# A change to a kernel

A Trainium2 kernel in raw Bass. Each change is traced through the code before it is run; then its result is given, and at the end why.

## The inputs

From the reference program:

~~~python
D_MODEL = 1024
BATCH = 1
SEQ = 512
DEPTH = 2
DEC_BATCH = 8
DEC_SEQ = 4
PAST_LEN = 1024
PAGE_SIZE = 128
N_BRANCH = 4
D_BR = D_MODEL // N_BRANCH
HEAD_DIM = 64
N_HEADS = D_BR // HEAD_DIM
CONV_W = 3
POOL_WINDOWS = (2, 4, 8, 16)
POOL_GROUP = D_BR // len(POOL_WINDOWS)
POOL_CTX = max(POOL_WINDOWS) - 1
RANK_W = D_MODEL // 16
RANK_A = D_MODEL // 16
RANK_G = D_MODEL // 8
D_CONV_IN = 3 * D_BR
D_RWKV_IN = 3 * D_BR + RANK_W + RANK_A + RANK_G
D_POOL_IN = D_BR
D_SB_IN = 3 * D_BR
D_IN = D_CONV_IN + D_RWKV_IN + D_POOL_IN + D_SB_IN
IN_SPLITS = (D_CONV_IN, D_CONV_IN + D_RWKV_IN, D_CONV_IN + D_RWKV_IN + D_POOL_IN)
RWKV_SPLITS = (D_BR, 2 * D_BR, 3 * D_BR, 3 * D_BR + RANK_W, 3 * D_BR + RANK_W + RANK_A)
D_FF = ((8 * D_MODEL // 3 + 127) // 128) * 128
N_MOD = 9
SB_BLOCK = 128
SB_BIAS_INIT = -8.0
EPS = 1e-6
LNX_EPS = 64e-5
kernel_name = 'hybrid_conv_rwkv7_pool_stickbreak_step'
~~~

The reference program's inputs, by name, type and shape:

~~~text
x_prompt: float32 [1, 512, 1024]
x_sample: float32 [8, 4, 1024]
c_prompt: float32 [1, 1024]
c_sample: float32 [8, 1024]
cache_k: float32 [2, 80, 128, 4, 64]
cache_v: float32 [2, 80, 128, 4, 64]
page_table: int32 [8, 8]
state_conv: float32 [2, 8, 2, 256]
state_shift: float32 [2, 8, 1024]
state_wkv: float32 [2, 8, 4, 64, 64]
state_pool: float32 [2, 8, 15, 256]
ada_w: float32 [2, 1024, 9216]
ada_b: float32 [2, 9216]
norm_g: float32 [2, 3, 1024]
w_ffn_up: float32 [2, 2, 1024, 5632]
w_ffn_down: float32 [2, 2, 2816, 1024]
w_in: float32 [2, 1024, 2816]
conv_w: float32 [2, 3, 256]
rwkv_mu: float32 [2, 1024]
rwkv_w0: float32 [2, 256]
rwkv_w2: float32 [2, 64, 256]
rwkv_a0: float32 [2, 256]
rwkv_a2: float32 [2, 64, 256]
rwkv_g2: float32 [2, 128, 256]
rwkv_k_k: float32 [2, 256]
rwkv_k_a: float32 [2, 256]
rwkv_r_k: float32 [2, 256]
rwkv_lnx_g: float32 [2, 256]
rwkv_lnx_b: float32 [2, 256]
pool_w: float32 [2, 4, 64, 64]
pool_scale: float32 [2, 256]
q_norm_g: float32 [2, 64]
k_norm_g: float32 [2, 64]
sb_bias: float32 [2, 4]
w_gate: float32 [2, 4, 1024, 1024]
w_branch: float32 [2, 4, 256, 1024]
w_out: float32 [2, 1024, 1024]
~~~

## The kernel

This version passes the check below. Parts that the changes do not touch are left out, as marked.

~~~python
from contextlib import ExitStack
import numpy as np
import concourse.bass as bass
from concourse import mybir
F32 = mybir.dt.float32
I32 = mybir.dt.int32
ALU = mybir.AluOpType
ACT = mybir.ActivationFunctionType
P = 128
D_MODEL, DEPTH = 1024, 2
KT = D_MODEL // P
TP, NSEQ, TD = 512, 8, 4
TS = NSEQ * TD
T = TP + TS
HALF = T // 2
# ... lines 16 to 95 left out
SPLIT = (2, 10)
PLAIN_FILLS = FILLS - 4 * (SPLIT[1] - SPLIT[0])
SPLIT_PE = {"B00": 1, "B11": 2, "B10": 3}
SPLIT_ACT = {n: i + 1 for i, n in enumerate(("first", "g11", "g22", "g21", "g12"))}
SPLIT_DVE = {n: i + 1 for i, n in enumerate(("U2", "U3", "m11", "c22", "c21", "m22", "c12", "m21", "m12"))}
def plain_fill(f):
    return f if f < 4 * SPLIT[0] else f - 4 * (SPLIT[1] - SPLIT[0])
# ... lines 103 to 115 left out
    before = [(a, b, c) for a in range(DEPTH) for b in range(2) for c in range(1, PAIRS + 1)
              if (a, b, c) < (l, f, r) and chunk_of(a, b, c) is not None]
# ... lines 118 to 121 left out
    before = [1 for a in range(DEPTH) for b in range(3) if (a, b) < (l, n) and norm_chunk(a, b) is not None]
# ... lines 123 to 146 left out
           ("gate", 24, 2 * FILLS), ("gate_b", 8, 8), ("out", 4, 4),
           ("up1", FT, FT), ("down1", DOWN, DOWN)] for l in range(DEPTH)]
UNIT0, UNITS = {}, 0
for _n, _k in (("up0", SINGLE), ("down0", DOWN), ("gate_b", 4), ("out", 4), ("up1", SINGLE), ("down1", DOWN)):
    UNIT0[_n] = UNITS
    UNITS += _k
LOAD0, PART0 = [{} for _ in range(DEPTH)], [{} for _ in range(DEPTH)]
LOADS = PARTS = 0
for _l in range(DEPTH):
    for _n, _k, _m in STAGES[_l]:
        LOAD0[_l][_n], PART0[_l][_n] = LOADS, PARTS
        LOADS, PARTS = LOADS + _k, PARTS + _m
TURNS_AT = {("in", 4): (0,), ("in", 8): (1, 2), ("in", 9): (3,), ("in", 10): (4,), ("gate", 0): (5,),
            ("gate", 1): (6,), ("gate", 2): (7,)}
def load_number(l, stage, i):
    return LOAD0[l][stage] + i
def unit_of(stage, i):
    return UNIT0[stage] + i
def in_half(n):
    j, c, hf = n // 4, n // 2 % 2, n % 2
    return (j, c, hf) if j else (j, hf, c)
def last_part(l, stage, n):
    if stage == "in":
        k = 4 * n + 4
    elif stage == "gate":
        k = n // 2 * 8 + 7 + n % 2
# ... lines 173 to 179 stand in the diff
    def upto(self, layer, n):
        return layer * (self.per_layer * self.unit) + (n * self.unit + self.credit)
def build(nc, xT, cT, cst_d, lp_d, pages_d, w_ada, w_up, w_down, w_in, w_gate, w_branch, w_out,
          cache_d, o_y, o_k, o_v, o_conv, o_shift, o_wkv, o_pool):
    ctx = ExitStack()
    with ctx:
        def sb(name, shape, dt=F32):
            return ctx.enter_context(nc.sbuf_tensor(name, shape, dt))
        def signal(name, per_layer, credit=0, unit=1):
            return Signal(ctx.enter_context(nc.semaphore(name)), per_layer, credit, unit)
        x = sb("x", [P, KT, T])
        u = sb("u", [P, KT, T])
        proj = sb("proj", [P, NIN, T])
        y = sb("y", [P, KT, T])
        ring = sb("ring", [P, R, PANEL])
        masked_room = sb("masked_room", [P, 16 * P])
        cst = sb("cst", [P, NCST])
        lp = sb("lp", [P, NLP])
        mod = sb("mod", [P, 72, 9])
        mod_a = sb("mod_a", [P, 24, 9])
        csil = sb("csil", [P, KT, 32])
        stage_out = sb("stage_out", [P, 2 * 18 + 8 * 9 + 2 * 9 * CTX])
        pages = sb("pages", [1, NSEQ * NPAGE], I32)
        ws = sb("ws", [P, 10760])
        hid, merged = proj, proj
        so_conv = stage_out[:, 0:36].rearrange("p (f n) -> p f n", f=2)
# ... lines 206 to 288 left out
        split_first, split_second = (masked_room[:, 1024 + HALF * i:1024 + HALF * i + HALF] for i in (1, 2))
        split_third, split_gate = sig_d[:, 0, :], sig_d[:, 1, :]
# ... lines 291 to 337 left out
        ps = ctx.enter_context(nc.psum_tensor("ps", [P, 8, 512], F32))
# ... lines 339 to 344 left out
                v = stage_out[:, 0:HALF] if i == 3 else rtail[:, HALF * i:HALF * i + HALF]
                return v.rearrange("p (k n) -> p k n", k=2)
            n = 3 * (t - 1) + (0, 1, None, 2)[i]
            v = proj[:, 20 + n // 2, HALF * (n % 2):HALF * (n % 2) + HALF] if n < 4 else \
                u[:, n - 4, HALF:T] if n < 8 else last_inner[:, :]
            return v.rearrange("p (k n) -> p k n", k=2)
        def hid_sum(c, i, k):
            if c == 0 and (i, k) == (3, 3):
                return rs[:, 0:HALF]
            return hid_sums[c][:, HID_ROOM[4 * i + k] if c == 0 else 4 * i + k, :]
        def gate_sum(i, k):
            return rs[:, 0:HALF] if (i, k) == (3, 3) else hid_sums[0][:, 4 * i + k, :]
        def out_sum(i, k):
            return hid_sums[2][:, 4 * (0, 2, 3, 1)[i] + k, :]
        def split_tok(i, k):
            if i < 2:
                return split_t12[:, i, k, :]
            if i == 2:
                return split_t3[:, k, :]
            return split_t4a[:, k, :] if k < 3 else split_t4b
        def split_sums(l, g):
            gate, room = (load_number(l, "gate", 2 * g + i) % R for i in range(2))
            a21 = ring[:, gate, 0:4 * 256].rearrange("p (k m) -> p k m", k=4)[:, :, P:256]
            s1, s2, s4 = (ring[:, room, 512 * i:512 * i + 512].rearrange("p (k m) -> p k m", k=4) for i in (1, 2, 3))
            return s1, s2, a21, s4
        def split_act(engine, l, g, name):
# ... lines 371 to 376 stand in the diff
            engine.wait_ge(part.sem, part.upto(0, PART0[l]["gate"] + 8 * g + k))
        def seven_bank(d, p, j):
            return (7 * p + j + (7, 2, 7)[d]) % 8
        def pair_pe(engine, l, f, r, name):
            engine.wait_ge(pr_pe.sem, pr_pe.upto(l, (f * PAIRS + r - 1) * len(PAIR_PE) + PAIR_PE[name]))
        def pair_act(engine, l, f, r, name):
            engine.wait_ge(pr_act.sem, pr_act.upto(l, (f * PAIRS + r - 1) * len(PAIR_ACT) + PAIR_ACT[name]))
        def pair_dve(engine, l, f, r, name):
            engine.wait_ge(pr_dve.sem, pr_dve.upto(l, (f * PAIRS + r - 1) * len(PAIR_DVE) + PAIR_DVE[name]))
        def pair_sums(engine, l, f, r, name):
            engine.wait_ge(pr_pool.sem, pr_pool.upto(l, pair_pool(f, r, name)))
        def panel_wait(engine, l, stage, i):
            n = load_number(l, stage, i)
            engine.wait_ge(loaded[n % R].sem, loaded[n % R].upto(0, n // R + 1))
            return n % R
        def slot(h):
            return 2 * (h % 2) + h // 2
        def gate_bank(f):
            return 6 if f == 5 else 4
        def squares(k):
            return sq[:, 0, :] if k == 0 else sq[:, 1, :] if k % 2 else gt[:, 0, :]
        def pair(b):
            return ps[:, 2 * b:2 * b + 2, 0:HALF]
        def halves(v):
            return v.rearrange("p (a n) -> p a n", a=2)
# ... lines 402 to 406 left out
        def settled(bank=None):
            if bank is None:
                nc.vector.memset(pause_col(), 0.0)
            else:
                nc.tensor.matmul(ps[:, bank, 0:1], cst[:, ONES:ONES + P], cst[:, 0:1], start=True, stop=True)
# ... lines 412 to 449 left out
        sq_done = signal("squares", 24)
        sq_sum = signal("squares_added", 3 * 5)
        sum_done = signal("square_sums", 3)
        rt_done = signal("roots", 4)
        un_done = signal("normed", 32)
        up_done = signal("u_prompt", 32)
        us_done = signal("u_sample", 3)
        t_sums = signal("token_sums", 2 * 4)
        h_sums = signal("hidden_sums", 2 * 13)
        w_sums = signal("weight_sums", UNITS * 4)
        wi_pe = signal("block_products", UNITS * 7)
        dn_act = signal("seven_scalar", 3 * 4)
        dn_dve = signal("seven_vector", 3 * 4 * 7)
        g_sums = signal("gate_token_sums", 5)
        o_sums = signal("merged_sums", 4)
        branch_pe = signal("last_branch_products", 4)
        gb_act = signal("last_gate_scalar", 4 * 5)
        gb_dve = signal("last_gate_vector", 4 * 5)
        wi_act = signal("up_scalar", 2 * SINGLE * 3)
        wi_dve = signal("up_vector", 2 * SINGLE * 6)
        h_done = signal("hidden", 2 * FT, credit=2)
        x_done = signal("x_tiles", 24, credit=2)
        in_done = signal("proj_halves", 44)
        merge_done = signal("merged", 8)
        fill_gate = signal("half_gates", PLAIN_FILLS, credit=1)
        fill_sum = signal("half_merged", PLAIN_FILLS, credit=1)
# ... lines 476 to 481 stand in the diff
        kn_ready = signal("k_normed", 1)
        wkv_ready = signal("wkv_ready", 1)
        mix_done = signal("mix_done", 1, credit=1)
        pool_in = signal("pool_in", 1)
        pool_pe = signal("pool_products", 1)
        pool_out = signal("pool_out", 1)
        qk_sq = signal("qk_squares", 2)
        qk_sum = signal("qk_sums", 2)
        qk_ms = signal("qk_logs", 2)
        qk_rt = signal("qk_roots", 1)
        qk_turned = signal("qk_rows_exchanged", 4, unit=16)
        vt_pe = signal("v_turned", 1)
        vt_act = signal("v_tokens", 1)
        qp_done = signal("q_padded", 1)
        cache_used = signal("cache_used", 32 + 4, credit=4)
        at_pe = signal("att_products", 4 * 3)
        at_dve = signal("att_vector", 4 * 3)
        at_act = signal("att_scalar", 4 * 3)
        run_done = signal("key_block_sums", 4 * 2)
        se_pe = signal("sample_products", 4)
        se_dve = signal("sample_vector", 6)
        se_act = signal("sample_scalar", 3)
        RW_PE, RW_DVE, RW_ACT = 10 + 2 * 3 + 1, 8 + 2 * 2 + 1, 6 + 2
        rp_pe = signal("rwkv_pre_products", 4)
        rp_dve = signal("rwkv_pre_vector", 6)
        rp_act = signal("rwkv_pre_scalar", 8)
# ... lines 508 to 516 left out
        vec = signal("vector_chain", VEC_LINKS)
        act_own = signal("scalar_chain", ACT_LINKS)
        block = ctx.enter_context(nc.Block())
        def page_number(engine, n, pg):
            odd, hf, s = n // 8 % 2, n // 4 % 2, n % 4
            at_ = (2 * s + odd) * NPAGE + (NPAGE - 1 - (4 * hf + pg))
            return engine.value_load(pages[0:1, at_:at_ + 1], min_val=0, max_val=NPHYS - 1)
# ... lines 524 to 629 left out
        def _(pool):
            pool.dma_start(pages[:, :], pages_d).then_inc(pages_loaded.sem, 16)
            pool.wait_ge(pages_loaded.sem, 16)
            for l in range(DEPTH):
# ... lines 634 to 641 left out
                def block_sums(stage, place, unit, n):
# ... lines 643 to 651 left out
                    nc.gpsimd.tensor_tensor(sums[:, 0], a21, a22, ALU.add).then_inc(w_sums.sem, 1)
# ... lines 653 to 661 left out
                def first_pair_sums(f, r):
                    for a, (a11, a12, a21, a22) in enumerate(pair_blocks(f, r)):
                        nc.gpsimd.tensor_tensor(pair_s1[:, a], a21, a22, ALU.add).then_inc(pr_pool.sem, 1)
                def inner_sums(f, r, name, to, top, low):
                    nc.gpsimd.tensor_tensor(to[0], low[:, 0:2], low[:, 2:4], ALU.add).then_inc(pr_pool.sem, 1)
# ... lines 667 to 753 left out
                    pool.wait_ge(sp_sums.sem, sp_sums.upto(l, 2))
                    nc.gpsimd.tensor_tensor(split_t4a, b21[:, 0:3], split_t12[:, 1, 0:3], ALU.subtract).then_inc(sp_sums.sem, 1)
                    nc.gpsimd.tensor_tensor(split_t4b, b21[:, 3], split_t12[:, 1, 3], ALU.subtract).then_inc(sp_sums.sem, 1)
                    pool.wait_ge(rp_pe.sem, rp_pe.upto(l, 2))
                    pool.wait_ge(rp_dve.sem, rp_dve.upto(l, 1))
                    nc.gpsimd.tensor_tensor(split_t3, b22, b12, ALU.subtract).then_inc(sp_sums.sem, 1)
                def split_weight_sums(g):
                    s = panel_wait(pool, l, "gate", 2 * g)
                    panel_wait(pool, l, "gate", 2 * g + 1)
                    w = ring[:, s, :].rearrange("p (k m) -> p k m", k=KT)
                    a11, a12, a21, a22 = w[:, 0:4, 0:P], w[:, 4:8, 0:P], w[:, 0:4, P:256], w[:, 4:8, P:256]
                    s1, s2, s3, s4 = split_sums(l, g)
                    done = 4 * (g - SPLIT[0])
                    nc.gpsimd.tensor_tensor(s1, a21, a22, ALU.add).then_inc(sp_weights.sem, 1)
                    pool.wait_ge(sp_weights.sem, sp_weights.upto(l, done + 1))
                    nc.gpsimd.tensor_tensor(s2, s1, a11, ALU.subtract).then_inc(sp_weights.sem, 1)
                    nc.gpsimd.tensor_tensor(s3, a11, a21, ALU.subtract).then_inc(sp_weights.sem, 1)
                    pool.wait_ge(sp_weights.sem, sp_weights.upto(l, done + 2))
                    nc.gpsimd.tensor_tensor(s4, a12, s2, ALU.subtract).then_inc(sp_weights.sem, 1)
                weight_sums(0)
                pool.wait_ge(x_done.sem, x_done.upto(l, 8))
                cache_loads(0, 4)
                for to, at, ready in ((k_turned, P_K, kn_ready), (q_turned, P_Q, qp_done)):
                    pool.wait_ge(ready.sem, ready.upto(l, 1))
                    for a in (0, HD):
                        pool.dma_start(to[a:a + HD, :, :], proj[HD - a:P - a, at:at + 2, 0:TP])\
# ... lines 780 to 787 stand in the diff
                for p in range(4):
                    block_sums("out", p, unit_of("out", p), 4)
                weight_sums(1)
        @block.tensor
        def _(pe_):
            def mm(out, lhsT, rhs, start=True, stop=True, skip=False):
                return nc.tensor.matmul(out, lhsT, rhs, start=start, stop=stop, skip_group_check=skip)
            def cmat(at, n=P, rows=P):
                return cst[0:rows, at:at + n]
            def tile(b, w, c0, rhs, k0=0, nk=KT, ks=256, first=True, last=True):
                for k in range(nk):
                    for hf in range(2):
                        m = mm(ps[:, 2 * b + hf, 0:HALF], w[:, k * ks + c0:k * ks + c0 + P],
                               rhs[:, k0 + k, hf * HALF:hf * HALF + HALF],
                               start=first and k == 0, stop=last and k == nk - 1)
                return m
            def keep_clock(n, bank):
                for _ in range(n):
                    mm(ps[:, bank, 0:MASKS], cmat(ONES), cst[:, 0:MASKS])
            def panel(l, stage, i):
                return panel_wait(pe_, l, stage, i)
            def sum_squares(l, n):
                if n:
                    pe_.wait_ge(dn_act.sem, dn_act.upto(l, 4 * n))
                elif l:
                    pe_.wait_ge(dn_act.sem, dn_act.upto(l, 0))
                for step, k in enumerate((0, 6, 7)):
# ... lines 815 to 818 left out
                    for hf in range(2):
                        m = mm(ps[:, SUM_BANK[n] + hf, 0:HALF], cmat(ONES), squares(k)[:, hf * HALF:hf * HALF + HALF],
# ... lines 821 to 824 left out
            def modulation(l, w, n, done, bank=6):
# ... lines 826 to 828 left out
                for kk in range(2):
                    for j in range(4):
                        m = mm(ps[32 * j:32 * j + 32, bank, 0:256], csil[:, 2 * kp + kk, :],
# ... lines 832 to 854 left out
            def ffn(l, f):
# ... lines 856 to 873 left out
                def pair(r):
                    rooms = [load_number(l, f"up{f}", 2 * r + a) % R for a in range(2)]
                    def plain(bank, w, v, first, done):
                        for k in range(4):
                            m = mm(ps[:, bank, 0:HALF], w(k), v(k), start=first and k == 0, stop=k == 3, skip=True)
# ... lines 879 to 883 left out
                    def inner(bank, at, w, v, first=True):
                        for k in range(2):
                            m = mm(ps[:, bank, QUARTER * at:QUARTER * at + QUARTER], w(k), v(k),
# ... lines 887 to 965 left out
                def product(bank, w, v, first, frees=False, u0=None):
                    for k in range(4):
                        if u0 is not None:
                            wait_u(l, 2 * f, u0 + k + 1)
                        m = mm(ps[:, bank, 0:HALF], w(k), v(k), start=first and k == 0, stop=k == 3, skip=True)
# ... lines 971 to 1092 left out
            def last_gates(l, fill):
                def product(bank, w, v, first, frees=False):
                    for k in range(4):
                        m = mm(ps[:, bank, 0:HALF], w(k), v(k), start=first and k == 0, stop=k == 3, skip=True)
# ... lines 1097 to 1144 left out
            for l in range(DEPTH):
# ... lines 1146 to 1150 left out
                def halves_in(a, b):
                    for n in range(a, b):
                        j, c, hf = in_half(n)
# ... lines 1154 to 1160 left out
                        for k in range(KT):
                            if n == 0:
                                wait_u(l, 1, k + 1)
                            m = mm(ps[:, 4 + n % 2, 0:HALF], ring[:, load_number(l, "in", j) % R,
                                                                       k * 256 + c * P:k * 256 + c * P + P],
                                   u[:, k, hf * HALF:hf * HALF + HALF], start=k == 0, stop=k == KT - 1)
# ... lines 1167 to 1191 left out
                def fill(f, a=0, b=10):
                    g, c, hf = f // 4, f // 2 % 2, f % 2
                    slots = [load_number(l, "gate", 2 * g + i) % R for i in range(2)]
                    cols = slice(hf * HALF, hf * HALF + HALF)
                    for j in range(a, b):
                        gate = j < KT
                        if j in (0, KT) and f % 4 == 0:
                            panel(l, "gate", 2 * g + j // KT)
                        if j == 0:
                            if f == 4 * SPLIT[1]:
                                split_act(pe_, l, SPLIT[1] - 1, "g11")
                            pe_.wait_ge(fill_gate.sem, fill_gate.upto(l, plain_fill(f) - (f == 5)))
                        if j == KT:
                            if f == 4 * SPLIT[1]:
                                split_dve(pe_, l, SPLIT[1] - 1, "m12")
                            pe_.wait_ge(fill_sum.sem, fill_sum.upto(l, plain_fill(f)))
                        k = j if gate else j - KT
                        m = mm(ps[:, gate_bank(f) if gate else 5, 0:HALF],
                               ring[:, slots[not gate], k * 256 + c * P:k * 256 + c * P + P],
                               (u if gate else y)[:, k if gate else BRANCH_ROWS[f // 16] + k, cols],
                               start=k == 0, stop=j in (KT - 1, KT + 1))
                        if j in (KT - 1, KT + 1):
# ... lines 1214 to 1217 left out
                def split_fill(g, n):
                    gate, branch = (load_number(l, "gate", 2 * g + i) % R for i in range(2))
                    s1, s2, s3, s4 = split_sums(l, g)
                    ready = 4 * (g - SPLIT[0])
                    first = g == SPLIT[0]
# ... lines 1223 to 1230 left out
                    def product(bank, w, v, start):
                        for k in range(4):
                            m = mm(ps[:, bank, 0:HALF], w(k), v(k), start=start and k == 0, stop=k == 3, skip=True)
                        m.then_inc(part.sem, 1)
                    def branch_half(bank, c, hf):
                        for k in range(2):
                            m = mm(ps[:, bank, 0:HALF], ring[:, branch, k * 256 + c * P:k * 256 + c * P + P],
                                   y[:, BRANCH_ROWS[g // 4] + k, hf * HALF:hf * HALF + HALF], start=k == 0, stop=k == 1)
                        return m
                    if n == 0:
                        panel(l, "gate", 2 * g)
                        if first:
                            pe_.wait_ge(fill_gate.sem, fill_gate.upto(l, 4 * SPLIT[0]))
# ... lines 1244 to 1246 left out
                    elif n == 1:
                        pe_.wait_ge(sp_weights.sem, sp_weights.upto(l, ready + 2))
                        pe_.wait_ge(sp_sums.sem, sp_sums.upto(l, 2))
                        if not first:
                            split_dve(pe_, l, g - 1, "m21")
# ... lines 1252 to 1255 left out
                    elif n == 3:
                        pe_.wait_ge(sp_weights.sem, sp_weights.upto(l, ready + 3))
                        pe_.wait_ge(sp_sums.sem, sp_sums.upto(l, 5))
                        split_dve(pe_, l, g, "U2")
                        product(6, weights(s3), sums(2), False)
                        panel(l, "gate", 2 * g + 1)
                        if first:
                            pe_.wait_ge(fill_sum.sem, fill_sum.upto(l, 4 * SPLIT[0]))
                        else:
                            split_dve(pe_, l, g - 1, "m12")
                        branch_half(5, 0, 0).then_inc(sp_branch.sem, 1)
                    elif n == 4:
                        if not first:
                            split_dve(pe_, l, g - 1, "c12")
                        product(7, weights(s1), sums(0), True)
                    elif n == 5:
                        split_dve(pe_, l, g, "U3")
                        product(6, raw(4, P), sums(3), False)
                        split_dve(pe_, l, g, "m11")
                        branch_half(5, 1, 1).then_inc(sp_branch.sem, 1)
                    elif n == 6:
                        pe_.wait_ge(sp_weights.sem, sp_weights.upto(l, ready + 4))
                        split_dve(pe_, l, g, "c22")
                        product(7, weights(s4), tok(4, HALF), False)
                    else:
                        split_dve(pe_, l, g, "c21")
                        branch_half(6, 1, 0).then_inc(sp_branch.sem, 1)
                        split_dve(pe_, l, g, "m22")
# ... lines 1284 to 1299 left out
                def cache_scores(turn):
                    odd, hf = turn // 2, turn % 2
                    for j in range(4):
                        pe_.wait_ge(cache_loaded[j].sem, cache_loaded[j].upto(l, 4 * (turn + 1)))
                    for f2 in range(2):
                        for j in range(4):
                            m = mm(ps[group(j), 6 + hf, :], qs[:, 2 * odd + f2, group(j)],
# ... lines 1307 to 1315 left out
                def cache_values(turn):
                    odd, hf = turn // 2, turn % 2
                    for j in range(4):
                        pe_.wait_ge(cache_loaded[j].sem, cache_loaded[j].upto(l, 16 + 4 * (turn + 1)))
                    for pg in range(4):
                        for j in range(4):
                            m = mm(ps[group(j), 6, odd * 256:odd * 256 + 256], keyT[:, 4 * hf + pg, group(j)],
# ... lines 1323 to 1393 left out
                def low_rank(b, rows, ft):
                    for hf in range(2):
                        c = slice(hf * HALF, hf * HALF + HALF)
                        m = mm(ps[:, 2 * b + hf, 0:HALF], lp[rows, W2A2 + ft * P:W2A2 + ft * P + P], xt2[rows, 0, c])
# ... lines 1398 to 1456 left out
                for tt in range(NTT):
                    def piece(k):
                        split_fill(SPLIT[0] + 2 * tt + k // 8, k % 8)
# ... lines 1460 to 1467 left out
                    for bank, at, v in ((2, 0, Bp), (2, 2 * P, Kp), (3, 0, stmp)):
                        for c in range(2):
                            m = nc.tensor.transpose(ps[:, bank, at + c * P:at + c * P + P], v[:, c, :], cmat(IDENT))
# ... lines 1471 to 1570 left out
                split_dve(pe_, l, SPLIT[1] - 1, "c12")
# ... lines 1572 to 1628 left out
        def _(act):
            own = [0]
            def link(layer, ins):
                own[0] += 1
                ins.then_inc(act_own.sem, 1)
                act.wait_ge(act_own.sem, act_own.upto(layer, own[0]))
# ... lines 1635 to 1638 left out
            def copy_modulation(l, chunk, done, number, bank=6):
                act.wait_ge(done.sem, done.upto(0, number))
                act.wait_ge(mod_pe.sem, mod_pe.upto(l, chunk))
                f(turned_mod, ps[:, bank, 0:256], ACT.Copy).then_inc(mod_act.sem, 1)
# ... lines 1643 to 1665 left out
            def norm(l, n):
                if l == n == 0:
                    log_and_exp_tables()
                    for k in range(KT):
# ... lines 1670 to 1682 left out
                for i, (a, b) in enumerate(((0, HALF), (HALF, TP)) if n == 1 else ((0, TP),)):
                    for k in range(KT):
# ... lines 1685 to 1722 left out
            for l in range(DEPTH):
# ... lines 1724 to 1752 left out
                def split_gates(g, name, v):
                    split_dve(act, l, g, name)
# ... lines 1755 to 1801 left out
                    m = f(halves(bv[:, ft, :]), pair(ft), ACT.Sigmoid, bias=col(A0 + ft))
                m.then_inc(rp_act.sem, 1)
                f(halves(e1[:, 0, :]), pair(3), ACT.Sigmoid, bias=col(W0)).then_inc(rp_act.sem, 1)
                gates(2, 3)
                act.wait_ge(rp_pe.sem, rp_pe.upto(l, 2))
                f(halves(e1[:, 1, :]), pair(3), ACT.Sigmoid, bias=col(W0 + 1)).then_inc(rp_act.sem, 1)
                for ft in range(2):
                    m = f(halves(gg[:, ft, :]), pair(ft), ACT.Copy)
                m.then_inc(rp_act.sem, 1)
                gates(3, 4)
                log_and_exp_tables()
                act.wait_ge(rp_dve.sem, rp_dve.upto(l, 3))
                link(l, f(xt2[:, :, :], xt2[:, :, :], ACT.Ln))
                f(xt2[:, :, :], xt2[:, :, :], ACT.Exp, scale=-0.5).then_inc(rp_act.sem, 1)
                act.wait_ge(rp_dve.sem, rp_dve.upto(l, 5))
                f(e2, e2, ACT.Exp)
                f(e1, e3, ACT.Exp)
                f(e3, e3, ACT.Exp, scale=-1.0).then_inc(rp_act.sem, 1)
                gates(4, 8)
                for tt in range(NTT):
                    def tile_pe(n):
                        return rw_pe.upto(l, n + tt * RW_PE)
                    def by_chunks(v):
                        return v.rearrange("p (c g) n -> p c (g n)", c=2)
                    def first(i):
                        g = SPLIT[0] + 2 * tt + i
# ... lines 1828 to 1833 stand in the diff
                        split_part(act, l, g, 3)
                        if g == SPLIT[0]:
                            act.wait_ge(fill_sum.sem, fill_sum.upto(l, 4 * SPLIT[0]))
                        f(split_gate, ps[:, 4, 0:HALF], ACT.Sigmoid).then_inc(sp_act.sem, 1)
                    def copy_two():
                        f(by_chunks(MA), ps[:, 2:4, 0:P], ACT.Copy)
                        f(by_chunks(MB), ps[:, 2:4, P:2 * P], ACT.Copy).then_inc(rw_act.sem, 1)
                    g0 = SPLIT[0] + 2 * tt
                    act.wait_ge(rw_pe.sem, tile_pe(2))
                    f(turned, ps[:, 2, :], ACT.Copy)
                    f(vt, ps[:, 3, 0:256], ACT.Copy).then_inc(rw_act.sem, 1)
                    if tt:
                        split_gates(g0 - 1, "c12", split_second)
                    act.wait_ge(rw_pe.sem, tile_pe(3))
                    f(by_chunks(MD), ps[:, 2:4, 0:P], ACT.Copy).then_inc(rw_act.sem, 1)
                    first(0)
                    act.wait_ge(rw_pe.sem, tile_pe(4))
                    copy_two()
                    act.wait_ge(rw_pe.sem, tile_pe(5))
                    f(MC.rearrange("p h n -> p (h n)"), ps[:, 2, 0:2 * P], ACT.Copy).then_inc(rw_act.sem, 1)
                    gate11(0)
                    act.wait_ge(rw_pe.sem, tile_pe(7))
                    copy_two()
                    split_gates(g0, "c22", split_third)
                    act.wait_ge(rw_pe.sem, tile_pe(9))
                    copy_two()
                    split_gates(g0, "c21", split_first)
                    split_gates(g0, "c12", split_second)
                    act.wait_ge(rw_pe.sem, tile_pe(11))
                    f(r0[:, 0:P], ps[:, 0, 0:P], ACT.Copy).then_inc(rw_act.sem, 1)
                    first(1)
                    gate11(1)
                    act.wait_ge(rw_pe.sem, tile_pe(14))
                    f(r0[:, P:2 * P], ps[:, 0, 0:P], ACT.Copy).then_inc(rw_act.sem, 1)
                    split_gates(g0 + 1, "c22", split_third)
                    split_gates(g0 + 1, "c21", split_first)
                split_gates(SPLIT[1] - 1, "c12", split_second)
# ... lines 1871 to 1876 stand in the diff
                gates(41, 42)
                act.wait_ge(rs_pe.sem, rs_pe.upto(l, 4))
                f(sat[0:TS, :], ps[0:TS, 1, 0:256], ACT.Copy).then_inc(rs_act.sem, 1)
                gates(42, 45)
                act.wait_ge(wkv_ready.sem, wkv_ready.upto(l, 1))
                act.dma_start(o_wkv[l, :, :, 1:9, :], lp[:, SWKV:SWKV + 2 * NSEQ * HD].rearrange(
                    "p (f s i) -> p f s i", f=2, s=NSEQ)).then_inc(wkv_stored.sem, 16)
                for q in range(2):
                    rows = slice(HD * q, HD * q + HD)
                    act.dma_start(o_wkv[l, rows, :, 0, :], sbd[rows, :, rows])\
                        .then_inc(wkv_stored.sem, 16)
                gates(45, 46)
                log_and_exp_tables()
                act.wait_ge(gn_pe.sem, gn_pe.upto(l, 2))
                for ft in range(2):
                    m = f(halves(e2[:, ft, :]), pair(ft), ACT.Ln, scale=1.0 / HD, bias=cst[:, BIAS + 2:BIAS + 3])
                link(l, m)
                f(e2, e2, ACT.Exp, scale=-0.5).then_inc(gn_act.sem, 1)
                gates(46, 48)
                for p in range(4):
                    unit = unit_of("gate_b", p)
                    act.wait_ge(wi_pe.sem, wi_pe.upto(l, 7 * unit + 1))
                    if p:
                        act.wait_ge(gb_dve.sem, gb_dve.upto(l, 5 * (p - 1) + 4))
                    else:
                        act.wait_ge(mix_done.sem, mix_done.upto(l, 1))
# ... lines 1903 to 1913 left out
                assert own[0] == ACT_LINKS, ("ACT_LINKS", own[0])
        @block.vector
        def _(dve):
            V = nc.vector
            own = [0]
            def link(layer, ins):
                own[0] = own[0] + 1
                ins.then_inc(vec.sem, 1)
                dve.wait_ge(vec.sem, vec.upto(layer, own[0]))
            def tt_(out, a, b, op):
                return V.tensor_tensor(out, a, b, op)
# ... lines 1925 to 1928 left out
            MUL, ADD, SUB, MAX = ALU.mult, ALU.add, ALU.subtract, ALU.max
# ... lines 1930 to 1934 left out
            def norm(l, n):
# ... lines 1936 to 1938 left out
                for i, (a, b) in enumerate(((0, HALF), (HALF, T)) if n == 1 else ((0, T),)):
                    dve.wait_ge(rt_done.sem, rt_done.upto(l, (1, 2, 4)[n] + i))
                    for k in range(KT):
# ... lines 1942 to 1948 left out
                def by_seq(v):
                    return v.unsqueeze(3).to_broadcast([P, KT, NSEQ, TD])
# ... lines 1951 to 1984 left out
            def seven(l, d):
                gate, chunks = (16, 40, 64)[d], len(SEVEN_CHUNKS[d])
                squares_next = d < 2 or l + 1 < DEPTH
                def add_prompt(m, hf, v):
                    a, b = hf * HALF, HALF if hf == 0 else TP
# ... lines 1990 to 1994 left out
                for p in range(4):
# ... lines 1996 to 1998 left out
                    def bank(j):
# ... lines 2000 to 2007 left out
                    tt_(second_out, first_out, bank(1), ADD).then_inc(dn_dve.sem, 1)
                    products(3)
                    tt_(third_out, first_out, bank(2), ADD).then_inc(dn_dve.sem, 1)
# ... lines 2011 to 2014 left out
                    tt_(fourth_out, third_out, bank(3), ADD).then_inc(dn_dve.sem, 1)
                    products(5)
                    drained(3)
                    tt_(second_out, fourth_out, bank(4), ADD).then_inc(dn_dve.sem, 1)
# ... lines 2019 to 2021 left out
                    tt_(third_out, third_out, bank(5), ADD).then_inc(dn_dve.sem, 1)
                    tt_(fourth_out, fourth_out, bank(5), ADD).then_inc(dn_dve.sem, 1)
# ... lines 2024 to 2027 left out
                    tt_(third_out, third_out, bank(6), ADD).then_inc(dn_dve.sem, 1)
# ... lines 2029 to 2050 left out
            def ffn(l, n):
# ... lines 2052 to 2060 left out
                def pair(r):
                    def blocks(v, a, b):
                        return v[:, QUARTER * a:QUARTER * b].rearrange("p (b n) -> p b n", n=QUARTER)
                    def got(bank, a, b):
                        return ps[:, bank, QUARTER * a:QUARTER * b]
# ... lines 2066 to 2228 left out
                dve.wait_ge(qk_rt.sem, qk_rt.upto(l, 1))
                k, q = proj[:, P_K:P_K + 2, :], proj[:, P_Q:P_Q + 2, :]
                stt(k, k, col(KN), sqk[:, 2:4, :], MUL, MUL).then_inc(kn_ready.sem, 1)
                link(l, stt(q, q, col(QN), sqk[:, 0:2, :], MUL, MUL))
                qv = qs[:, :, :].rearrange("p (o f) (j d g a t) -> p o f j d g a t", o=2, j=4, d=2, g=2, a=2)
                qt = q[:, :, TP:T].rearrange("p f (j o t) -> p o f j t", o=2, t=TD)
                for a in range(2):
                    r = slice(64 * a, 64 * a + 64)
                    for odd in range(2):
                        for f2 in range(2):
                            m = V.tensor_copy(qv[r, odd, f2, :, odd, f2, a, :], qt[r, odd, f2, :, :])
                m.then_inc(qp_done.sem, 1)
            def bank_run(b):
                return ps[:, b:b + 3, :].rearrange("p b n -> p (b n)")[:, 0:NZ]
            def fill_merge(l, f):
                dst = merged[:, f // 2 % KT, f % 2 * HALF:f % 2 * HALF + HALF]
                dve.wait_ge(part.sem, part.upto(0, PART0[l]["gate"] + 2 * f + 2))
                dve.wait_ge(fill_gate.sem, fill_gate.upto(l, plain_fill(f) + 1))
                o = dst if f < 16 else prod_d
                ins = tt_(o, sig_d[:, f % 2, :], ps[:, 5, 0:HALF], MUL)
                if f >= 16:
                    link(l, ins)
                    ins = tt_(dst, dst, prod_d, ADD)
                ins.then_inc(fill_sum.sem, 1)
            def split_add(l, g, name, out, a, bank, k):
                split_part(dve, l, g, k)
# ... lines 2255 to 2268 stand in the diff
                split_add(l, g, "U3", split_third, split_first, 6, 4)
            def split_merge_11(l, g):
                split_act(dve, l, g, "g11")
                split_branch(dve, l, g, "B00")
                split_merge(l, g, split_gate, 5, 0, 0)
            def split_sum_22(l, g):
                split_dve(dve, l, g, "U3")
                split_add(l, g, "c22", split_third, split_third, 7, 5)
            def split_sum_21(l, g):
                split_add(l, g, "c21", split_first, split_first, 6, 6)
            def split_merge_22(l, g):
                split_act(dve, l, g, "g22")
                split_branch(dve, l, g, "B11")
                split_merge(l, g, split_third, 5, 1, 1)
            def split_sum_12(l, g):
                split_dve(dve, l, g, "U2")
                split_add(l, g, "c12", split_second, split_second, 7, 7)
            def split_last_merges(l, g):
                split_act(dve, l, g, "g21")
                split_branch(dve, l, g, "B10")
                split_merge(l, g, split_first, 6, 1, 0)
                split_act(dve, l, g, "g12")
                split_part(dve, l, g, 8)
                split_merge(l, g, split_second, 5, 0, 1)
            def merges(l, a, b):
                for n in range(a, b):
                    fill_merge(l, n)
            def evict(l, a, b):
                for n in range(a, b):
                    j, c, hf = in_half(n)
                    dve.wait_ge(part.sem, part.upto(0, PART0[l]["in"] + n + 1))
                    V.tensor_copy(proj[:, 2 * IN_ORDER[j] + c, hf * HALF:hf * HALF + HALF], ps[:, 4 + n % 2, 0:HALF])\
# ... lines 2301 to 2468 left out
            def rwkv_tiles(l):
                for tt in range(NTT):
                    def tile_pe(n):
                        dve.wait_ge(rw_pe.sem, rw_pe.upto(l, n + tt * RW_PE))
                    g0 = SPLIT[0] + 2 * tt
# ... lines 2474 to 2543 left out
                            split_second_sum(l, g0 + 1)
                        else:
                            split_sum_22(l, g0 + 1)
                        tile_pe(13 + 3 * ch)
                        for q in range(2):
                            r = slice(64 * q, 64 * q + 64)
                            m = tt_(sbd[r, :, r], stmp[r, :, r], ps[r, 0:2, P:P + HD], ADD)
                        m.then_inc(rw_dve.sem, 1)
                        dve.wait_ge(rw_dve.sem, rw_dve.upto(l, 10 + 2 * ch + tt * RW_DVE))
                    split_sum_21(l, g0 + 1)
                    split_merge_22(l, g0 + 1)
                    tile_pe(17)
                    V.tensor_copy(yb[:, :, c], ps[:, 2:4, 0:P]).then_inc(rw_dve.sem, 1)
                    if tt + 1 < NTT:
                        states_ahead(tt + 1)
                    split_sum_12(l, g0 + 1)
            def rwkv_sample(l):
                def small(v):
                    return v[0:TS, :, 0:TS]
                def sbank(b):
                    return ps[0:TS, b, 0:P].rearrange("p (h n) -> p h n", h=NH)
                def masked(o, n, at):
                    got = ps[0:TS, 0:2, n * 2 * TS:n * 2 * TS + 2 * TS].rearrange("p q (f n) -> p q f n", f=2)
                    mask = cst[0:TS, at:at + TS].unsqueeze(1).unsqueeze(1).to_broadcast([TS, 2, 2, TS])
                    return tt_(small(o).rearrange("p (q f) n -> p q f n", q=2), got, mask, MUL)
                ends = e1[:, :, TP:T].rearrange("p f (s t) -> p f s t", s=NSEQ)[:, :, :, TD - 1]
# ... lines 2570 to 2575 stand in the diff
                tt_(small(ME), small(MA), across(cst[0:TS, IDENT:IDENT + TS], NH), ADD)
                masked(LakT, 2, S4U)
                masked(MrbT, 3, LE4)
                masked(MrkT, 4, LE4).then_inc(rs_dve.sem, 1)
                dve.wait_ge(rs_pe.sem, rs_pe.upto(l, 2))
                V.tensor_copy(small(MD), sbank(0))
                V.tensor_copy(stmp[:, :, 0:TS], ps[:, 7, 0:2 * TS].rearrange("p (f n) -> p f n", f=2))\
                    .then_inc(rs_dve.sem, 1)
                merges(l, 40, 41)
                dve.wait_ge(rs_pe.sem, rs_pe.upto(l, 3))
                tt_(small(MF), small(ME), sbank(0), ADD).then_inc(rs_dve.sem, 1)
                merges(l, 41, 42)
                dve.wait_ge(rs_act.sem, rs_act.upto(l, 3))
                seqm = over(cst[0:TS, SEQM:SEQM + NSEQ], 256)
                tt_(sam[0:TS], across(sat[0:TS, :], NSEQ), seqm, MUL).then_inc(rs_dve.sem, 1)
                dve.wait_ge(rs_pe.sem, rs_pe.upto(l, 5))
                V.tensor_copy(yb[:, :, TP:T], ps[:, 7, 2 * TS:4 * TS].rearrange("p (f n) -> p f n", f=2))
                dve.wait_ge(rs_pe.sem, rs_pe.upto(l, 6))
                tt_(sam[0:TS], across(vt[0:TS, :], NSEQ), seqm, MUL).then_inc(rs_dve.sem, 1)
                st = lp[:, SWKV:SWKV + 2 * NSEQ * HD].rearrange("p (f s i) -> p f s i", f=2, s=NSEQ)
                link(l, tt_(st, st, pends.unsqueeze(3).to_broadcast([P, 2, NSEQ, HD]), MUL))
                merges(l, 42, 44)
                dve.wait_ge(rs_pe.sem, rs_pe.upto(l, 7))
                tt_(st, st, ps[:, 2:4, :].rearrange("p f (s i) -> p f s i", s=NSEQ), ADD)\
                    .then_inc(wkv_ready.sem, 1)
            def gate_sums(l, i):
# ... lines 2602 to 2616 left out
            def last_gates(l):
                def out_sums(i):
                    return hid_sums[2][:, 4 * (0, 2, 3, 1)[i]:4 * (0, 2, 3, 1)[i] + 4, :]
                m11, m12, m21, m22 = (merged[:, 0:4, 0:HALF], merged[:, 0:4, HALF:T], merged[:, 4:8, 0:HALF],
                                      merged[:, 4:8, HALF:T])
                for p in range(4):
# ... lines 2623 to 2642 left out
                    for q in range(2):
                        m = merged[:, 2 * p + q, :]
# ... lines 2645 to 2651 left out
                    if p == 1:
                        dve.wait_ge(merge_done.sem, merge_done.upto(l, 4))
                        tt_(out_sums(0), m12, m11, SUB).then_inc(o_sums.sem, 1)
                dve.wait_ge(merge_done.sem, merge_done.upto(l, 8))
                dve.wait_ge(o_sums.sem, o_sums.upto(l, 1))
                tt_(out_sums(1), m22, out_sums(0), SUB).then_inc(o_sums.sem, 1)
                tt_(out_sums(2), m22, m12, SUB).then_inc(o_sums.sem, 1)
                dve.wait_ge(o_sums.sem, o_sums.upto(l, 2))
                tt_(out_sums(3), m21, out_sums(1), SUB).then_inc(o_sums.sem, 1)
# ... lines 2661 to 2685 left out
            for l in range(DEPTH):
# ... lines 2687 to 2710 left out
                assert own[0] == VEC_LINKS, ("VEC_LINKS", own[0])
def kernel(**a):
# ... lines 2713 to 2741 left out
    def panels(w, n):
        return c(w.reshape(L, KT, P, n, 256).transpose(0, 3, 2, 1, 4).reshape(L * n, P, PANEL))
    ada = a["ada_w"].reshape(L, CHUNK, 2, P, 9, D_MODEL).transpose(0, 4, 1, 3, 2, 5)
    up = a["w_ffn_up"].reshape(L, 2, KT, P, 2, FT, P).transpose(0, 1, 5, 3, 2, 4, 6)
# ... lines 2746 to 2750 left out
    gate = a["w_gate"][:, order].reshape(L, 4, KT, P, 4, 256).transpose(0, 1, 4, 3, 2, 5)
# ... lines 2752 to 2754 left out
    arrays = {
        "xT": c(feat(tokens)), "cT": c(np.concatenate([feat(cond), np.zeros((P, KT, 32 - 9), np.float32)], 2)), "constants": constants(), "params": c(np.stack(packs)),
# ... lines 2757 to 2762 left out
    outs = {"o_y": (P, KT, T), "o_k": (L, P, 2, T), "o_v": (L, P, 2, T), "o_conv": (L, P, 2, 18),
            "o_shift": (L, P, 8, 9), "o_wkv": (L, P, 2, 9, HD), "o_pool": (L, P, 2, 9 * CTX)}
    nc = bacc.Bacc("TRN2", target_bir_lowering=False, num_devices=1)
    ins = [nc.dram_tensor(k, v.shape, mybir.dt.from_np(v.dtype), kind="ExternalInput").ap()
           for k, v in arrays.items()]
    outp = [nc.dram_tensor(k, s, F32, kind="ExternalOutput").ap() for k, s in outs.items()]
    build(nc, *ins, *outp)
# ... lines 2770 to 2786 left out
~~~

## The check

Each version is built for the chip and then run in the instruction-level simulator with its race detector on. The run must end, and the outputs must be finite and agree with the reference within bounds. A version can fail by a data race, a semaphore race, a deadlock, NaN or inf, wrong values, a read of memory that it has not written, or a refusal by the build. The simulator fills memory that was never written with NaN and refuses most reads of bytes that still belong to an earlier tile.

## Change 1, to the kernel above

~~~diff
--- before.py
+++ after.py
@@ -173,7 +173,7 @@
     else:
         k = n + 1
     return PART0[l][stage] + k
-VEC_LINKS, ACT_LINKS, RW_LINKS = 146, 15, 5
+VEC_LINKS, ACT_LINKS, RW_LINKS = 122, 15, 5
 class Signal:
     def __init__(self, sem, per_layer, credit=0, unit=1):
         self.sem, self.per_layer, self.credit, self.unit = sem, per_layer, credit, unit
@@ -371,6 +371,9 @@
             engine.wait_ge(sp_act.sem, sp_act.upto(l, (g - SPLIT[0]) * len(SPLIT_ACT) + SPLIT_ACT[name]))
         def split_dve(engine, l, g, name):
             engine.wait_ge(sp_dve.sem, sp_dve.upto(l, (g - SPLIT[0]) * len(SPLIT_DVE) + SPLIT_DVE[name]))
+        def split_added(engine, l, g, k):
+            if g >= 4:
+                engine.wait_ge(sp_added.sem, sp_added.upto(l, 4 * (g - 4) + k))
         def split_branch(engine, l, g, name):
             engine.wait_ge(sp_branch.sem, sp_branch.upto(l, (g - SPLIT[0]) * len(SPLIT_PE) + SPLIT_PE[name]))
         def split_part(engine, l, g, k):
@@ -476,6 +479,7 @@
         sp_sums = signal("split_token_sums", 5)
         sp_weights = signal("split_weight_sums", 4 * (SPLIT[1] - SPLIT[0]))
         sp_branch = signal("split_branch_products", len(SPLIT_PE) * (SPLIT[1] - SPLIT[0]))
+        sp_added = signal("split_gates_added", 4 * (SPLIT[1] - 4))
         sp_act = signal("split_scalar", len(SPLIT_ACT) * (SPLIT[1] - SPLIT[0]))
         sp_dve = signal("split_vector", len(SPLIT_DVE) * (SPLIT[1] - SPLIT[0]))
         so_ready = signal("states_staged", 3)
@@ -780,8 +784,16 @@
                             .then_inc(qk_turned.sem, 16)
                 cache_loads(4, 32)
                 split_token_sums()
+                split_weight_sums(SPLIT[0])
                 for g in range(*SPLIT):
-                    split_weight_sums(g)
+                    if g + 1 < SPLIT[1]:
+                        split_weight_sums(g + 1)
+                    if g >= 4:
+                        for name, v, c, hf in (("m11", split_gate, 0, 0), ("m22", split_third, 1, 1),
+                                               ("m21", split_first, 1, 0), ("m12", split_second, 0, 1)):
+                            dst = merged[:, (2 * g + c) % KT, hf * HALF:hf * HALF + HALF]
+                            split_dve(pool, l, g, name)
+                            nc.gpsimd.tensor_tensor(dst, dst, v, ALU.add).then_inc(sp_added.sem, 1)
                 pool.wait_ge(gn_dve.sem, gn_dve.upto(l, 1))
                 for p in range(4):
                     block_sums("gate_b", 2 * p, unit_of("gate_b", p), 4)
@@ -1828,6 +1840,7 @@
                         split_part(act, l, g, 1)
                         if g > SPLIT[0]:
                             split_dve(act, l, g - 1, "m21")
+                            split_added(act, l, g - 1, 3)
                         f(split_first, ps[:, 4, 0:HALF], ACT.Copy).then_inc(sp_act.sem, 1)
                     def gate11(i):
                         g = SPLIT[0] + 2 * tt + i
@@ -1871,6 +1884,7 @@
                 act.wait_ge(rs_pe.sem, rs_pe.upto(l, 1))
                 f(turned[0:TS, :], ps[0:TS, 2, :], ACT.Copy)
                 f(vt[0:TS, :], ps[0:TS, 3, 0:256], ACT.Copy).then_inc(rs_act.sem, 1)
+                split_added(act, l, SPLIT[1] - 1, 4)
                 gates(40, 41)
                 act.wait_ge(rs_pe.sem, rs_pe.upto(l, 3))
                 f(r0[0:TS, :], ps[0:TS, 2, 0:256], ACT.Copy).then_inc(rs_act.sem, 1)
@@ -2255,14 +2269,11 @@
                 tt_(out, a, ps[:, bank, 0:HALF], ADD).then_inc(sp_dve.sem, 1)
             def split_merge(l, g, v, bank, c, hf):
                 dst = merged[:, (2 * g + c) % KT, hf * HALF:hf * HALF + HALF]
-                ins = tt_(v if g >= 4 else dst, v, ps[:, bank, 0:HALF], MUL)
-                if g >= 4:
-                    link(l, ins)
-                    ins = tt_(dst, dst, v, ADD)
-                ins.then_inc(sp_dve.sem, 1)
+                tt_(v if g >= 4 else dst, v, ps[:, bank, 0:HALF], MUL).then_inc(sp_dve.sem, 1)
             def split_second_sum(l, g):
                 if g > SPLIT[0]:
                     split_dve(dve, l, g - 1, "m12")
+                    split_added(dve, l, g - 1, 4)
                 split_act(dve, l, g, "first")
                 split_add(l, g, "U2", split_second, split_first, 6, 2)
             def split_third_sum(l, g):
@@ -2570,6 +2581,7 @@
                 scaled_states(slice(TP, T), TS, (pends, ends))
                 scaled_keys(l, slice(TP, T), TS, ends, NSEQ).then_inc(rs_dve.sem, 1)
                 split_last_merges(l, SPLIT[1] - 1)
+                split_added(dve, l, SPLIT[1] - 1, 4)
                 dve.wait_ge(rs_pe.sem, rs_pe.upto(l, 1))
                 link(l, masked(MA, 0, S4U))
                 masked(MB, 1, S4L)
~~~

### Trace

1. The diff, hunk by hunk.
 - `VEC_LINKS` goes from 146 to 122; it sizes the per-layer count of `vec`.
 - New `split_added(engine, l, g, k)`: waits on `sp_added` for 4*(g-4)+k, only for g >= 4.
 - New semaphore `sp_added`, 4*(10-4) = 24 per layer.
 - Pool: `split_weight_sums(2)` is hoisted; the loop runs g+1's sums, then for g >= 4 four adds `dst += v` on `merged` (= `proj`) tiles, each after a `split_dve` wait.
 - Act `first`: adds `split_added(g-1, 3)` before `split_first` is written.
 - Act tail: `split_added(9, 4)` before `gates(40, 41)`.
 - Vector `split_merge`: only the product, in place in `v`, incrementing `sp_dve`; link and add removed.
 - Vector `split_second_sum`: `split_added(g-1, 4)` before U2.
 - Vector `rwkv_sample`: `split_added(9, 4)` after `split_last_merges`.

2. Constants. `own[0]` in the vector block reaches 146 at its assert; the check is per layer. The links removed per layer are one per merge with g >= 4: groups 4..9, four merges each, 24. 146-24 = 122. `sp_dve` still has nine increments per group, one per merge, so `SPLIT_DVE` numbering holds. `sp_added` gets 24 per layer from g = 4..9, matching `per_layer`. For g = 9, k = 4, the wait is 4*5+4 = 24. Closed.

3. Order of pool adds against `SPLIT_DVE`: U2 1, U3 2, m11 3, c22 4, c21 5, m22 6, c12 7, m21 8, m12 9. Pool order m11, m22, m21, m12 rises, so k = 1, 2, 3, 4 mark those adds. Values: m11 = `split_gate`, m22 = `split_third`, m21 = `split_first`, m12 = `split_second`, as in `split_merge_11`, `split_merge_22` and `split_last_merges`. Columns: m11 (c 0, hf 0), m22 (1, 1), m21 (1, 0), m12 (0, 1); the same as the merge calls. Shapes are [P, 258] F32, all in SBUF, legal on the Pool engine, which touches no PSUM here.

4. Room reuse of `split_first`. Overwritten by act `first` of g+1: now waits `split_added(g, 3)`, the m21 add. Other writers in the split: `c21` by vector in `split_sum_21`, after `first` of that group through the U3 chain, act's sigmoid g21 and vector's m21 product. Those follow act's `first`, which had waited. Closed.

5. Room reuse of `split_second`. Its first writer in g+1 is U2, in `split_second_sum`, which waits `split_added(g, 4)`. Later writers c12, g12 and the m12 product follow U2. Since pool's completions of k = 1..3 precede or are counted with k = 4, is count 4 proof of all four adds? All four increments come from pool alone, so 4 means all four done. Count 3 likewise: could adds 1, 2 and 4 supply it without add 3? The Trainium skill's GPSIMD page says each core starts the next instruction when its own share is finished, and completion requires all eight cores; instruction N+1 cannot complete before N, because each core does its shares in order.

6. Room reuse of `split_third` (m22 product, read by add k = 2). Next writer is U3 of g+1: `split_add(l, g, "U3", split_third, split_first, 6, 4)`. Vector runs `split_second_sum` for that group before U3, which has waited for all four adds of g. Vector issues in order after its own wait. Closed by that wait.

7. Room reuse of `split_gate` (m11 product, read by add k = 1). Next writer is act's `gate11` for g+1: `f(split_gate, ps[:, 4, 0:HALF], ACT.Sigmoid)`, with `split_part(act, l, g, 3)` before it. On act, `first(i)` precedes `gate11(i)` for the same group, and `first` waits `split_added(g-1, 3)`, which covers k = 1. So closed on act's own stream. After g = 9, `sig_d` is rewritten by `gates(40, 41)`: `split_added(act, l, 9, 4)` stands before it. For g = 2, 3 the product goes straight to `dst` from `v`, protected by the old m21/m12 waits.

8. Is `split_gate` of g = 4 written while earlier readers remain? For g = 3 → 4, `split_added(3, ...)` is a no-op; the old waits on m21 cover it. `gate11(4)` writes `split_gate`, last read by vector m11 of g = 3, ordered by `split_dve(3, "m21")`.

9. `dst` ordering. Group 4's dst is `merged[:, (8+c)%8]` = tiles 0, 1. Earlier writers are plain fills f = 0..3 (g = 0) on vector; f < 16 writes `dst`. Pool waits for m11 of g = 4, an increment by vector after `fill_merge` of f 0..3. Does vector's later increment imply completion of the earlier write? Queues are strict FIFO, and pool's m11 count is many instructions on; PE also waited `fill_sum` 4*SPLIT[0] before its first branch. Act waits `fill_sum` 8 before gate11(2). So writes of fills 0..7 are transitively seen. Group 6 takes tiles 4, 5, written by split merges of g = 2: `sp_dve` counts cover those. Group 8 takes tiles 0, 1, previously added by pool for g = 4: the same pool core, same partitions in order, yet does a race detector need a semaphore? Pool's add m11 of g = 8 waits `split_dve(8, "m11")` = 6*9+3 = 57; vector reached there after `split_added(7, 4)`, so pool's earlier adds are ordered through vector. Closed.

10. After the split: `fill_merge` of f = 40.. (g = 10, 11) reads and adds `dst` tiles (f//2)%8 = 4, 5, 6, 7, last added by pool in g = 6, 7. Vector waits `split_added(9, 4)` before `merges(l, 40, 41)`. `last_gates` then reads tiles 0..7 on vector, after that. `merge_done` and `o_sums` lie behind. Closed.

11. Deadlock. Pool now runs sums for g+1 before the adds of g. `split_weight_sums(g+1)` waits for `panel_wait` of gate loads 2(g+1) and 2(g+1)+1, and writes s1, s2, s4 into `ring[:, room, 512 * i...]` and s3 over a21 in the gate slot. The loader's wait for slot release depends on PE parts of earlier panels; R is left out. At g = 4, pool needs panel 2*5+1 = 11 loaded, whose slot was freed by panel 11-R. If R were small, that freeing could need group 4, while group 4's end does not need pool's adds of g = 4; it needs adds of g = 3 (none). At g = 5 pool is blocked on panel 13; vector's U2 for g = 5 needs adds of g = 4, which pool has issued before `split_weight_sums(6)`. So `split_weight_sums(6)` waits for panels 12, 13, freed at the latest by groups below 6, whose progress needs weight sums up to 5 and adds up to 4: both done. No cycle, provided no release rests on group 6 itself.

12. Adds of g wait on m12 of g, issued by vector in the next tile's or next group's stretch. For g = 4, m12 must precede `split_second_sum(5)`, which waits for m12 and then the add. Vector already waited on its own m12, so it issues earlier. For PE: `product` of g+1 needs weight sums of g+1, issued by pool before adds of g. Sums for g+2 come after adds of g, whose last wait is m12 of g; m12 needs part 8 of g, which needs weights up to g and adds up to g-1. No cycle. For act, `first(g+1)` waits add 3 of g, needing m21; m21 needs g21, which act performs in `split_gates(g, "c21")` before `first(g+1)`. But at tile ends: for g0+1, act does g21 then, next tile, `split_gates(g0 - 1, "c12", split_second)` and then `first(0)`. That also precedes it. Vector merges m21 before its U2 of g+1 and needs g12, issued on act ahead of `first`. Closed.

13. Weight-sum rooms: for g+1 they live in that group's own panels, so hoisting overwrites nothing of group g. s3 overwrites a21 (columns P..256 of k 0..3), which PE reads in `raw(4, P)` only as the other half k 4..7. The semaphore numbers `done = 4*(g-2)` follow program order as before. The hoist of sums for g = 2 is the same position as before.

14. Pool and vector share the SBUF port; that costs time only. The product in `v`: m11 in place, `v = split_gate * ps` written where it is read, element for element, as earlier. Removing `link` leaves vector's next split step after m11 reading another room, c22 reading `split_third`, and vector no longer reads the product in `v` back, so no bare read-after-write. Values: `dst + v` is the same sum.

15. Wrap-up of semaphores across layers: layer 1's `sp_added.upto(1, ...)` starts at 24, reached at the end of layer 0. In layer 1 `split_sums` tiles and `split_gate` first writers follow the layer 0 waits. The pool's `gn_dve` wait after the loop follows adds of g = 9, which vector reaches only after those adds; no circle.

16. Forecast. The riskiest access is act's rewrite of `split_gate` in `gate11` while pool's m11 add may still read it; `split_added(act, l, g - 1, 3)` in `first` on the same queue closes it, as `split_added(..., 4)` closes `split_second` and the `dst` tiles. The unseen loader lines are the remaining doubt. A pass is expected.

Verdict before the run: it passes the check (chance of passing: 83 in 100).

### Result

The version passed the check.

## Why change 1 passed

A near version failed with a data race:

~~~text
RaceCondition: Single-core race (core 0)
WRITE(ws) without proper synchronization with prior op READ(ws) which is Pool instruction #445, but this WRITE is only synchronized with Pool instructions through #443.
Prior Instruction I-4391 :  PL TensorTensor wait:S[split_vector]>=69 out=[dt.float32@proj_set+1904:[[11968, 128], [1, 272]]] in=[dt.float32@proj_set+1904:[[11968, 128], [1, 272]], dt.float32@ws_set+3264:[[10760, 128], [1, 272]]] op=AluOpType.add  update:S[split_gates_added]++1
[cut]
~~~

From that version to this one:

~~~diff
--- before.py
+++ after.py
@@ -1885,4 +1885,5 @@
                 f(turned[0:TS, :], ps[0:TS, 2, :], ACT.Copy)
                 f(vt[0:TS, :], ps[0:TS, 3, 0:256], ACT.Copy).then_inc(rs_act.sem, 1)
+                split_added(act, l, SPLIT[1] - 1, 4)
                 gates(40, 41)
                 act.wait_ge(rs_pe.sem, rs_pe.upto(l, 3))
~~~

Pool now performs the group adds, so each product must stay in its room until Pool has read it. The easiest place to break is after group 9, where no later `first` or `split_second_sum` follows to wait. `split_third, split_gate = sig_d[:, 0, :], sig_d[:, 1, :]`, and fill 40 uses `sig_d[:, f % 2, :]`, index 0, which is the room of `split_third`. `split_added(act, l, SPLIT[1] - 1, 4)` before `gates(40, 41)` makes Act wait for count 4*5+4 = 24, all of Pool's adds.

The near version lacks only that line. Its message names Pool's read under `S[split_vector]>=69`: (9-2)*9+6, so m22 of group 9. The output offset 1904 is 3*544+272, tile (2*9+1)%8 = 3, second half. The write is ordered only through Pool #443, two before #445. If only adds are counted there, #443 is m12 of group 8, which vector's `split_added(l, 8, 4)` covers. The message does not name the writer; it is likely the sigmoid of fill 40 on Act, whose lines are left out. The rule, from the message: a write needs a wait that covers the earlier read by another engine.

On a chip. No chip run of this version is shown, and a pass in the simulator leaves that open.

The trace in hindsight. Step 7 decided it: it found that `sig_d` is rewritten by `gates(40, 41)` after group 9 and named the wait that stands before it; the near run confirms that this wait is needed. Step 3 is false in "[P, 258] F32": T is 512+32 = 544, so HALF is 272, as the message prints. Step 6 names only U3 as the next writer of `split_third`; for group 9 it is likely fill 40, which step 7 covers. Step 14's "c22" as vector's next split step and step 11's loader rest on left-out lines. The pass settles, for the simulator, the doubt about the loader and a deadlock.

To carry over. When the last read of a scratch room moves to another engine, list every later writer of that memory, through all aliases and past the last loop trip, and check that each is ordered after the new reader's count, by its own wait, by an earlier wait on its own stream or through another engine that waited.
